# A change to a kernel

A Trainium2 kernel in raw Bass. Each change is traced through the code before it is run; then its result is given, and at the end why.

## The inputs

From the reference program:

~~~python
D_MODEL = 1024
BATCH = 1
SEQ = 256
DEPTH = 2
A_HEADS = 4
A_DK = 64
A_DV = 64
B_HEADS = 8
B_GROUPS = 2
B_HPG = B_HEADS // B_GROUPS
B_DH = 64
C_HEADS = 4
C_DH = 64
MIX_WIDTH = A_HEADS * A_DV + B_HEADS * B_DH + C_HEADS * C_DH
D_FF = 4 * D_MODEL
ROPE_THETA = 500000.0
ROT_DIM = B_DH // 4
EPS = 1e-6
NEG_BIG = -1e30
POS_BIG = 1e30
TINY = 1e-30
HGRN_CHUNK = 64
CMP_BLOCK = 32
CMP_STRIDE = 16
CMP_HIDDEN = 128
SEL_BLOCK = 64
SEL_TOPK = 16
WINDOW = 512
NSA_QBLOCK = 64
FOX_QBLOCK = 128
IN_SPLIT = (
    A_HEADS * A_DK, A_HEADS * A_DK, A_HEADS * A_DV, A_HEADS * A_DV,
    B_HEADS * B_DH,
    B_GROUPS * B_DH, B_GROUPS * B_DH,
    B_GROUPS * B_DH, B_GROUPS * B_DH,
    B_GROUPS * B_DH, B_GROUPS * B_DH,
    3 * B_HEADS,
    C_HEADS * C_DH, C_HEADS * C_DH, C_HEADS * C_DH, C_HEADS,
)
IN_WIDTH = sum(IN_SPLIT)
CTX_LEN = 256
GRID_W = 64
HALF = 0.5
D_FF_2 = 2816
N_ADA = 9
CONV_CH = 384
CONV_K = 31
N_HEADS = 8
Q_LORA = 384
KV_LORA = 256
QK_NOPE = 64
def setup_inputs(seed=0):
    out = dict(first_inputs(seed))
    for name, value in second_inputs(seed + 1).items():
        if name != "x":
            out[name + "_2"] = value
    return out
def setup_inputs(seed=0):
    import zlib
    import numpy as np
    out = dict(_drawn_inputs(seed))
    spreads = {}
    factors = {'norm1_g': 2.701,
     'hgrn_lb_logits': 4.128,
     'hgrn_onorm_g': 7.458,
     'nsa_qn_g': 8.0,
     'nsa_kn_g': 8.0,
     'nsa_cmp_pos': 8.0,
     'fox_qn_g': 8.0,
     'fox_kn_g': 8.0,
     'fox_fb': 54.104,
     'ctx_2': 8.0,
     'c_ctx_2': 3.484,
     'b_ada_2': 5.036,
     'g_ffn1_2': 8.0,
     'g_mix_2': 8.0,
     'b_dw_2': 63.257,
     'ln_g_conv_2': 64.0,
     'ln_b_conv_2': 64.0,
     'b_pw_conv_2': 50.68,
     'g_qnorm_2': 8.0,
     'w_uq_2': 4.855,
     'g_kvnorm_2': 8.0,
     'b_fourier_2': 57.067,
     'b_bgate_2': 41.358,
     'g_ffn2_2': 8.0,
     'g_final_2': 7.745}
    for name, (base, spread) in spreads.items():
        noise = np.random.default_rng([zlib.crc32(name.encode()), seed]).standard_normal(out[name].shape)
        drawn = base * np.exp(spread * noise) if base else spread * noise
        out[name] = jnp.asarray(drawn.astype(out[name].dtype))
    for name, factor in factors.items():
        out[name] = (out[name] * factor).astype(out[name].dtype)
    return out
~~~

## The kernel

This version passes the check below. Parts that the changes do not touch are left out, as marked.

~~~python
from contextlib import ExitStack
import itertools
import numpy as np
import concourse.bass as bass
from concourse import mybir
F32 = mybir.dt.float32
U32 = mybir.dt.uint32
F32R = mybir.dt.float32r
BF16 = mybir.dt.bfloat16
ALU = mybir.AluOpType
ACT = mybir.ActivationFunctionType
AX_X = mybir.AxisListType.X
P = 128
D = 1024
KT = D // P
T = 256
TT = T // P
DEPTH = 2
# ... lines 19 to 21 left out
DH = 64
# ... lines 23 to 29 left out
FF1 = 4 * D // P
# ... lines 31 to 35 left out
QH = 8
NOPE = 64
ROPE = 32
# ... lines 39 to 41 left out
COL_GROUP = 32
COL_GROUPS = 4
# ... lines 44 to 49 stand in the diff
class Segment:
    def __init__(self, pattern, chunk, times, at):
        self.pattern, self.chunk, self.times, self.at = pattern, chunk, times, at
class Group:
    def __init__(self, m, at, i, per):
        self.m, self.at, self.i, self.per = m, at, i, per
# ... lines 56 to 58 left out
        self.first, self.last = first, last
SLOTS = 4
SLOT_TILES = 8
# ... lines 62 to 73 left out
ADA_FROM = [0] + list(itertools.accumulate(ADA_QUADS))
# ... lines 75 to 78 left out
ALL_ROWS = 72 * DEPTH
ROWS_AT, ROW_STAGES = {}, (("ffn1", 0, FF2), ("ffn1_out", 0, KT), ("mrg_conv", 0, KT), ("mrg_four", 0, KT),
                           ("ffn2", 0, FF2), ("ffn2_out", 0, KT), ("ffn1", 1, FF2),
                           ("ffn1_out", 1, KT))
# ... lines 83 to 88 stand in the diff
def stream_plan():
    plan, chunk, group, split0 = {}, 0, 0, 0
    order = []
# ... lines 92 to 96 left out
        rows = (8,) if l == 0 else ()
# ... lines 98 to 104 left out
    for name, l, n, tiles, split in order:
        own = {"in_a": 1, "ffn1": 2, "ffn1_out": 3, "ffn2": 2, "ffn2_out": 3, "mrg_conv": 2,
               "mrg_four": 2}.get(name, len(tiles))
        early, shift = AHEAD.get((name, l), AHEAD.get(name, (1, 0)))
        plan[name, l] = Product(chunk, group, n, tiles, split, split0, own, early, shift)
        chunk += n * len(tiles)
# ... lines 111 to 116 stand in the diff
    return next(n for n in range(2, 2 * SLOTS + 1, 2) if n * chunks % SLOTS == 0)
def segments():
    out, seen, pos = [], {}, 0
    for lin in PLAN.values():
# ... lines 121 to 214 left out
    row, col = np.repeat(np.arange(T // 64), 64), np.tile(np.arange(64), T // 64)
# ... lines 216 to 228 left out
    rows = {}
# ... lines 230 to 296 left out
    rows = np.concatenate([a["w_ada_2"][l].T.reshape(72, P, 8, P) for l in range(DEPTH)], 0)
# ... lines 298 to 305 left out
        for which in range(2):
# ... lines 307 to 317 left out
        up = zip(tiles(a[f"w1_{name}_2"][l]), tiles(a[f"w3_{name}_2"][l]))
# ... lines 319 to 354 left out
class Semaphores:
    def __init__(self, sem):
# ... lines 357 to 363 left out
        self.ctx_in = sem("ctx_in")
        self.squares = sem("squares")
# ... lines 366 to 371 stand in the diff
        self.hn_rs = sem("hn_rs")
# ... lines 373 to 397 left out
        self.blocks = sem("blocks")
# ... lines 399 to 449 left out
        self.w_hi = sem("w_hi")
        self.w_lo = sem("w_lo")
        self.norm_value = sem("norm_value")
        self.norm_hi = sem("norm_hi")
        self.hid_lo = sem("hid_lo")
        self.split_normed = sem("split_normed")
# ... lines 456 to 458 left out
        self.mrg_lo = sem("mrg_lo")
# ... lines 460 to 464 left out
def kernel_program(nc, streams, consts, params, x_cm, ctx_cm, out_cm, blocks=(1, 2)):
    with ExitStack() as stack:
# ... lines 467 to 472 left out
        def sem(name):
            return stack.enter_context(nc.semaphore(name))
        ring_at = free[0]
        ring = [sb(f"ring{n}", [P, SLOT_TILES * P]) for n in range(SLOTS)]
        w_lo = [nc.alloc_sbuf_tensor_at(f"w_lo{n}", [P, SLOT_TILES * P], F32R, offset=ring_at + 4 * SLOT_TILES * P * n)
                for n in range(SLOTS)]
        w_hi = sb("w_hi", [P, SLOTS, SLOT_TILES * P], F32R)
        res = sb("res", [P, KT, 2 * T])
        hn_hi = sb("hn_hi", [P, KT, 2 * T], F32R)
        hn_lo = sb("hn_lo", [P, KT, 2 * T], F32R)
        hid = sb("hid", [P, FF2 * 2 * T])
        hid_at = free[0] - 4 * FF2 * 2 * T
        work_at = free[0]
        work = sb("work", [P, 14336])
        up_hi = nc.alloc_sbuf_tensor_at("up_hi", [P, FF1, T], F32R, offset=hid_at)
        up_lo = nc.alloc_sbuf_tensor_at("up_lo", [P, FF1, T], F32R, offset=work_at + 4 * 4608)
        hid_hi = nc.alloc_sbuf_tensor_at("hid_hi", [P, FF2, 2 * T], F32R, offset=hid_at)
        hid_lo_a = nc.alloc_sbuf_tensor_at("hid_lo_a", [P, FF2 - 2, 2 * T], F32R, offset=work_at + 4 * 4096)
        hid_lo_b = nc.alloc_sbuf_tensor_at("hid_lo_b", [P, 2, 2 * T], F32R, offset=work_at + 4 * 2048)
        mrg_hi = nc.alloc_sbuf_tensor_at("mrg_hi", [P, KT, 2 * T], F32R, offset=hid_at + 4 * 10 * 2 * T)
        mrg_lo = nc.alloc_sbuf_tensor_at("mrg_lo", [P, KT, 2 * T], F32R, offset=work_at + 4 * 4096)
# ... lines 494 to 503 left out
        masks_at = free[0] - 4 * P
# ... lines 505 to 510 stand in the diff
            for n in sizes:
# ... lines 512 to 523 left out
        ident, ones_d = const(0, "ident"), const(0, "ones_d")
# ... lines 525 to 545 left out
        (sm_b, pr_b, pt_b, rstd, lnb, fa_b, _, vtok_b, sg, kc, sga, mix_b, ada_row) = carve(
            work, [1024, 1024, 1024, 512, 512, 2048, 2048, 1792, 512, 512, 512, 2048, 512])
# ... lines 548 to 584 left out
        sumsq = rstd
# ... lines 586 to 588 left out
        used = [sem(f"used{s}") for s in range(SLOTS)]
        drained = [sem(f"drained{p}") for p in range(2)]
        s = Semaphores(sem)
        def turns(eng, lin, tail=0):
            per = period(lin.cpg)
            first = per if lin.chunk < SLOTS or lin.both_early else 0
            first = min(first, lin.n)
            end = (lin.n - tail) // per
            if end - first // per < 2:
                for m in range(lin.n):
                    yield Group(m, m, 0, per)
                return
            for m in range(first):
                yield Group(m, m, 0, per)
            with eng.Fori(first // per, end) as i:
                for j in range(per):
                    yield Group(i * per + j, j, i, per)
            for m in range(end * per, lin.n):
                yield Group(m, m, 0, per)
# ... lines 608 to 620 left out
        def slot_of(lin, g, c):
            return (lin.chunk + g.at * lin.cpg + c) % SLOTS
# ... lines 623 to 636 left out
        def wait_last(eng, lin):
            chunk = lin.chunk + (lin.n - 1) * lin.cpg + lin.own - 1
            eng.wait_ge(used[chunk % SLOTS], chunk // SLOTS + 1)
        def second_of(lin):
            if len(lin.split) > 1:
                return Group(0, 0, 0, period(lin.cpg)), lin.split[1]
            return Group(1, 1, 0, period(lin.cpg)), lin.split[0]
# ... lines 644 to 655 stand in the diff
                              ALU.subtract).then_inc(s.w_lo, 1)
        def first_split(split, eng, lin):
            split(eng, lin, Group(0, 0, 0, period(lin.cpg)), 0)
        def splits_ahead(split, eng, lin, g, following=None):
            for j in range(1, len(lin.split) + 1):
                split_ahead(split, eng, lin, g, j, following)
        def split_ahead(split, eng, lin, g, j, following=None):
# ... lines 663 to 673 left out
        def wait_split(pe, lin, g, c):
            pe.wait_ge(s.w_lo, split_number(lin, g, lin.split.index(c)) + 1)
        def split_product(pe, lin, g, c, dst, wait_part, x_hi, x_lo, start=True, stop=True, order=None, by_row=False):
            wait_split(pe, lin, g, c)
            slot = slot_of(lin, g, c)
            order = order or range(lin.tiles[c])
            def low_pass(k):
                if g.at == 0:
                    wait_part(0, k)
                pe.matmul(dst, w_lo[slot][:, k * P:(k + 1) * P], x_hi(k), start=(start and k == order[0]), stop=False)
            def high_passes(k):
                high = w_hi[:, slot, k * P:(k + 1) * P]
                pe.matmul(dst, high, x_hi(k), start=False, stop=False)
                if g.at == 0:
                    wait_part(1, k)
                return pe.matmul(dst, high, x_lo(k), start=False, stop=(stop and k == order[-1]))
            if by_row and g.at == 0:
                for k in order:
                    low_pass(k)
                    mm = high_passes(k)
            else:
                for k in order:
                    low_pass(k)
                for k in order:
                    mm = high_passes(k)
            mm.then_inc(used[slot_of(lin, g, c)], 1)
# ... lines 700 to 703 left out
        def parity(lin, g):
            return (lin.group + g.at) % 2
        def wait_banks(pe, lin, g):
            before = (lin.group + g.at) // 2 + g.i * (g.per // 2)
            if not (isinstance(before, int) and before == 0):
                pe.wait_ge(drained[parity(lin, g)], before)
        def wait_products(eng, lin, g):
            c = lin.own - 1
            eng.wait_ge(used[slot_of(lin, g, c)], turn_of(lin, g, c) + 1)
# ... lines 713 to 721 left out
        def modulation(l):
            return mods[:, l, :].rearrange("p (n k c) -> p n k c", n=9, k=8)
# ... lines 724 to 800 left out
        SHIFT, SCALE, GATE = (0, 3, 6), (1, 4, 7), (2, 5, 8)
        LAST_NORM = 5 * DEPTH
        OUT_LINS = [(a, l) for l in range(DEPTH) for a in ("wo", "down")] + [
            (a, l) for l in range(DEPTH) for a in ("ffn1_out", "mix_out", "ffn2_out")]
        def norm_width(n):
            return T if n < 2 * DEPTH or n >= LAST_NORM - 1 else 2 * T
        def is_split(n):
# ... lines 808 to 848 stand in the diff
                for k in range(KT):
                    pe.wait_ge(s.squares, k + 1)
                    mm = pe.matmul(mean_bank(0), ones_d, sq[:, k, 0:T], start=(k == 0), stop=(k == KT - 1))
                mm.then_inc(s.mean_sq, 1)
                return
            if is_late(n):
# ... lines 855 to 876 stand in the diff
                out.append(Unit("cmp", tt))
# ... lines 878 to 1227 left out
        MIX_PARTS = (slice(0, 2), slice(2, 6), slice(6, 8))
        def mix_part(k):
            return 1 if k < 2 else 2 if k < 6 else 3
        def mix_high(act, l, part):
            rows = MIX_PARTS[part]
            act.activation(hn_hi[:, rows, 0:T], mixt[:, rows, :], ACT.Copy).then_inc(s.mix_hi, 1)
        def mix_low(dve, l, part):
            rows = MIX_PARTS[part]
            dve.wait_ge(s.mix_hi, 3 * l + part + 1)
            dve.tensor_tensor(hn_lo[:, rows, 0:T], mixt[:, rows, :], hn_hi[:, rows, 0:T].bitcast(F32),
                              ALU.subtract).then_inc(s.mix_lo, 1)
# ... lines 1239 to 1245 stand in the diff
            dst = [bank[2 * parity(lin, at[0][0])][:, 0:w]]
            if at[1][0].m:
                dst.append(bank[2 * parity(lin, at[1][0])][:, 0:w])
                wait_banks(pe, lin, at[1][0])
            else:
                dst.append(bank[2 * parity(lin, at[0][0]) + 1][:, 0:w])
            wait_banks(pe, lin, at[0][0])
            slot = [slot_of(lin, *at[c]) for c in range(2)]
# ... lines 1254 to 1260 stand in the diff
                    pe.matmul(dst[c], w_hi[:, slot[c], k * P:(k + 1) * P], hn_hi[:, k, 0:w], start=False, stop=False)
# ... lines 1262 to 1271 stand in the diff
                if isinstance(g.m, int) and g.m < 2:
# ... lines 1273 to 1277 left out
        def hid_low(row):
            return hid_lo_a[:, row, :] if row < FF2 - 2 else hid_lo_b[:, row - FF2 + 2, :]
        def hidden_product(pe, lin, g, before, w):
            for c in range(lin.own):
                row = 8 * c
                split_product(pe, lin, g, c, bank[2 * parity(lin, g)][:, 0:w],
# ... lines 1284 to 1289 stand in the diff
                wait_banks(pe, lin, g)
                split_product(pe, lin, g, 0, bank[2 * parity(lin, g)][:, 0:T],
                              lambda part, k: pe.wait_ge((s.norm_hi, s.split_normed)[part], KT * n + k + 1),
# ... lines 1293 to 1295 left out
        def compress_pe(pe, l, m, lin, g, c):
            which, part = divmod(m, 4)
# ... lines 1298 to 1313 left out
        def block1_pe(pe, l):
# ... lines 1315 to 1389 left out
            for m in range(lin.n):
                g = Group(m, m, 0, period(1))
                wait_banks(pe, lin, g)
                split_product(pe, lin, g, 0, bank[2 * parity(lin, g)][:, 0:T],
                              lambda part, k: pe.wait_ge((s.mix_hi, s.mix_lo)[part], 3 * l + mix_part(k)),
# ... lines 1395 to 1400 stand in the diff
                    split_product(pe, lin, g, c, bank[2 * parity(lin, g)][:, 0:T],
                                  lambda part, k: pe.wait_ge(s.up_lo, FF1 * l + 8 * c + k + 1),
                                  lambda k: up_hi[:, 8 * c + k, :], lambda k: up_lo[:, 8 * c + k, :],
                                  start=(c == 0), stop=(c == lin.cpg - 1))
        def compress_row(act, l, which, lin, g, c):
            slot = slot_of(lin, g, c)
# ... lines 1407 to 1450 left out
        def block1_act(act, l):
# ... lines 1452 to 1541 left out
            for g, prev in turns_behind(act, lin):
                if prev is not None:
# ... lines 1544 to 1547 left out
                    if not (isinstance(prev.m, int) and prev.m < 2):
                        act.wait_ge(s.up_lo, prev.m + (FF1 * l - 1))
                    act.activation(tmp3[:, q, 0:T], tmp2[:, q, 0:T], ACT.Square).then_inc(s.up_v, 1)
                if g is not None:
                    splits_ahead(split_high, act, lin, g, PLAN["down", l])
# ... lines 1553 to 1558 stand in the diff
            if l < DEPTH - 1:
                return PLAN["in_t", l + 1]
            return PLAN["ffn1", 0] if 2 in blocks else None
# ... lines 1562 to 1573 left out
        def square(dve, k, c0, c1):
            dve.tensor_tensor(pr_b[:, c0:c1], res[:, k, c0:c1], res[:, k, c0:c1], ALU.mult)
            dve.drain()
            return dve.tensor_tensor(sumsq[:, c0:c1], sumsq[:, c0:c1], pr_b[:, c0:c1], ALU.add)
        def square_last(dve, c):
            t = slice(c * T, (c + 1) * T)
            dve.tensor_tensor(pr_b[:, t], res[:, KT - 1, t], res[:, KT - 1, t], ALU.mult).then_inc(s.squares, 1)
        def is_last(g):
            return isinstance(g.m, int) and g.m == KT - 1
# ... lines 1583 to 1605 stand in the diff
            if lin.split:
# ... lines 1607 to 1640 left out
        def block1_dve(dve, l):
# ... lines 1642 to 1731 left out
            if last:
                dve.wait_ge(s.ctx_in, 16)
                if 2 in blocks:
                    dve.wait_ge(s.consts2, 32)
                    dve.drain()
# ... lines 1737 to 1743 stand in the diff
                pool.wait_ge(s.blocks, 2 * l)
            pool.memset(sc_b, 0.0).then_inc(s.zeroed, 1)
            pool.wait_ge(s.zeroed, l + 1)
            pool.wait_ge(s.mean_sq, streams_before(2 * l) + 1)
# ... lines 1748 to 1750 left out
            for w in range(2):
                wait_drained(pool, PLAN["in_t", l], 14 + w)
                for g in range(2):
                    rows = slice(g * DH, g * DH + DH)
                    for h in range(2):
                        src = proj[rows, 14 + w, 16 * h:16 * h + 16 * N_CMP].rearrange("p (n l) -> p l n", l=16)
# ... lines 1757 to 1762 stand in the diff
            return 2 if l < DEPTH - 1 else 1
# ... lines 1764 to 1855 left out
        def rows_ready(dve, name, l):
# ... lines 1857 to 1873 left out
                halve_dve(dve, 1, 2)
# ... lines 1875 to 1893 stand in the diff
            dve.drain()
            for g in turns(dve, lin, tail=2):
                if lin.cpg > lin.own:
# ... lines 1897 to 1902 stand in the diff
                        t = slice(c * T, (c + 1) * T)
# ... lines 1904 to 1906 left out
                        if c == w // T - 1:
                            last.then_inc(drained[parity(lin, g)], 1)
# ... lines 1909 to 1911 left out
                for c in range(w // T):
                    t = slice(c * T, (c + 1) * T)
                    last = dve.scalar_tensor_tensor(out=res[:, g.m, t], in0=bank[2 * parity(lin, g)][:, t],
                                                    scalar=mod[:, GATE[which], g.m, c:c + 1], in1=res[:, g.m, t],
# ... lines 1916 to 1922 stand in the diff
            for j in (2, 3):
                split_ahead(split_low, dve, lin, g, j, following)
        def ffn_pe(pe, l, which):
# ... lines 1926 to 1941 stand in the diff
                    split_product(pe, lin, g, c, bank[2 * parity(lin, g) + c][:, 0:w], lambda part, k: None,
# ... lines 1943 to 1965 left out
        def after_ffn(l, which):
            if which == 0:
                return PLAN["conv_in", l]
            return PLAN["ffn1", l + 1] if l < DEPTH - 1 else None
        def ffn_dve(dve, l, which):
# ... lines 1971 to 1975 left out
            for g, prev in turns_behind(dve, lin):
                if g is not None:
                    split_ahead(split_low, dve, lin, g, 1, out)
                if prev is not None:
# ... lines 1980 to 1988 left out
                    dve.tensor_tensor(low[:, 0:w], tmp3[:, q, 0:w], hid_hi[:, prev.m, 0:w].bitcast(F32),
                                      ALU.subtract).then_inc(s.hid_lo, 1)
                if g is not None:
                    split_ahead(split_low, dve, lin, g, 2, out)
                    if lin.cpg > lin.own:
                        if l == 0 and which == 0 and isinstance(g.m, int) and g.m == 0:
                            dve.wait_ge(s.crow, 1)
# ... lines 1996 to 2002 stand in the diff
            u0 = sum(len(fourier_steps(i)) for i in range(l))
# ... lines 2004 to 2201 left out
        def key_pair(copy, eng, l, m, *how):
# ... lines 2203 to 2207 left out
            last.then_inc(drained[parity(lin, g)], 1)
        def block2_pe(pe, l):
            n = 2 * DEPTH + 3 * l
# ... lines 2211 to 2217 stand in the diff
            for m in range(lin.n):
# ... lines 2219 to 2289 left out
                    latent_values(pe, units, i - 2)
# ... lines 2291 to 2298 stand in the diff
            ffn_pe(pe, l, 2)
# ... lines 2300 to 2393 left out
        def block2_dve(dve, l):
# ... lines 2395 to 2466 left out
                between_units(branch_dve, dve, l, i)
# ... lines 2468 to 2476 stand in the diff
                pool.wait_ge(s.padded, l)
# ... lines 2478 to 2547 left out
        def _(dve):
# ... lines 2549 to 2567 left out
            else:
                dve.drain()
                for k in range(KT):
                    dve.tensor_copy(sq[:, k, 0:T], res[:, k, 0:T]).then_inc(s.final, 1)
        @block.gpsimd
        def _(pool):
            pool.wait_ge(s.consts, 32)
            for l in range(DEPTH):
# ... lines 2576 to 2587 stand in the diff
    from concourse import mybir as _mybir
# ... lines 2589 to 2604 left out
~~~

## The check

Each version is built for the chip and then run in the instruction-level simulator with its race detector on. The run must end, and the outputs must be finite and agree with the reference within bounds. A version can fail by a data race, a semaphore race, a deadlock, NaN or inf, wrong values, a read of memory that it has not written, or a refusal by the build. The simulator fills memory that was never written with NaN and refuses most reads of bytes that still belong to an earlier tile.

## Change 1, to the kernel above

~~~diff
--- before.py
+++ after.py
@@ -44,6 +44,7 @@
 class Product:
     def __init__(self, chunk, group, n, tiles, split, split0, own, early, shift):
         self.early, self.shift = early, shift
+        self.third_by_pool = False
         self.chunk, self.group, self.n, self.tiles, self.cpg = chunk, group, n, tiles, len(tiles)
         self.split, self.split0, self.own = split, split0, own
         self.both_early = (tiles[:2] == (8, 8) and split == (0, 1)) or (tiles == (8,) and split == (0,) and n > 10)
@@ -83,6 +84,9 @@
 for name, l, n in ROW_STAGES:
     ROWS_AT[name, l] = sum(ADA_CHUNKS) + sum(x[2] for x in ROW_STAGES[:len(ROWS_AT)])
 assert ROWS_AT["ffn1_out", 1] + KT - 2 == ALL_ROWS
+THIRD_BY_POOL = (("ffn1", 0), ("conv_in", 0), ("ffn2", 0), ("ffn1", 1), ("conv_in", 1))
+MEAN_BEHIND = 2
+VALUES_EARLY = 7
 AHEAD = {"in_t": (3, 1), "up": (3, 1), "down": (2, 1), ("ffn1", 0): (2, 0), ("ffn2", 0): (2, 0), ("conv_in", 0): (2, 0),
          ("ffn1", 1): (2, 0), ("conv_in", 1): (2, 0), ("ffn2", 1): (3, 1),
          ("ffn2_out", 1): (2, 1)}
@@ -111,6 +115,8 @@
         split0 += n * len(split)
         if name not in ("cmp", "ada", "uv"):
             group += n
+    for name, l in THIRD_BY_POOL:
+        plan[name, l].third_by_pool = True
     return plan
 PLAN = stream_plan()
 def period(chunks):
@@ -366,6 +372,13 @@
         self.mean_sq = sem("mean_sq")
         self.rstd = sem("rstd")
         self.row_sq = sem("row_sq")
+        self.half_out = sem("half_out")
+        self.ctx_sq = sem("ctx_sq")
+        self.ctx_ms = sem("ctx_ms")
+        self.ctx_rs = sem("ctx_rs")
+        self.ctx_v = sem("ctx_v")
+        self.ctx_hi = sem("ctx_hi")
+        self.ctx_lo = sem("ctx_lo")
         self.hn_sq = sem("hn_sq")
         self.hn_ms = sem("hn_ms")
         self.hn_ln = sem("hn_ln")
@@ -505,6 +518,10 @@
         mask_parts = nc.alloc_sbuf_tensor_at("mask_parts", [P, 2, P], BF16, offset=masks_at)
         ident_b, causal_b = mask_parts[:, 0, :], mask_parts[:, 1, :]
         sq = work[:, 4096:8192].rearrange("p (m t) -> p m t", t=2 * T)
+        mix_normed = work[:, 8192:12288].rearrange("p (m t) -> p m t", t=2 * T)
+        ctx_normed = hid[:, FF1 * T:(FF1 + KT) * T].rearrange("p (m t) -> p m t", t=T)
+        ctx_sum = hid[:, (FF1 + KT) * T:(FF1 + KT + 1) * T]
+        ctx_tmp = hid[:, (FF1 + KT + 1) * T:(FF1 + KT + 2) * T]
         bank = [stack.enter_context(nc.psum_tensor(f"bank{b}", [P, 512], F32)) for b in range(8)]
         def carve(buffer, sizes):
             at, out = 0, []
@@ -644,12 +661,17 @@
         def early_splits(split, eng, lin):
             for j in range(1, lin.early):
                 split(eng, lin, Group(0, 0, 0, period(lin.cpg)), j)
-        def split_low(eng, lin, g, j):
+        def split_low(eng, lin, g, j, third=False):
             n_split = len(lin.split)
             at = Group(g.m, g.at + j // n_split, g.i, g.per)
             c = lin.split[j % n_split]
             slot = slot_of(lin, at, c)
             number = split_number(lin, g, j)
+            if lin.third_by_pool and isinstance(number, int):
+                if number == lin.split0 + 2 and not third:
+                    return
+                if number in (lin.split0 + 2, lin.split0 + 3):
+                    eng.wait_ge(s.w_lo, number)
             eng.wait_ge(s.w_hi, number + 1)
             w = lin.tiles[c] * P
             eng.tensor_tensor(w_lo[slot][:, 0:w], ring[slot][:, 0:w], w_hi[:, slot, 0:w].bitcast(F32),
@@ -808,41 +830,69 @@
             return n < LAST_NORM
         def is_late(n):
             return n < 2 * DEPTH and n % 2 == 1
+        def is_halved(n):
+            return 2 * DEPTH < n < LAST_NORM - 1
+        def parts(n):
+            return 2 if is_halved(n) else 1
+        def means_of(n):
+            return 1 if n == 2 * DEPTH else norm_width(n) // T
+        def halved_before(n):
+            return sum(is_halved(i) for i in range(n))
+        def rows_before(n):
+            return KT * sum(parts(i) for i in range(n))
         def streams_before(n):
-            return sum(norm_width(i) // T for i in range(n))
+            return sum(means_of(i) for i in range(n))
         def squares_before(n):
             return (KT - 1) * n + streams_before(n)
         def mean_bank(c):
             return bank[7 - c][:, 0:T]
         def values_before(n):
-            return KT * (n - min(n, 2 * DEPTH) // 2)
+            return KT * sum(parts(i) for i in range(n) if not is_late(i))
+        def normed(n, c, k):
+            if n == 2 * DEPTH and c:
+                return ctx_normed[:, k, :]
+            rows = mix_normed if n == 2 * DEPTH + 2 else sq
+            return rows[:, k, c * T:(c + 1) * T]
+        def rstd_act(act, n, c):
+            t = slice(c * T, (c + 1) * T)
+            act.wait_ge(s.mean_sq, streams_before(n) + c + 1)
+            act.activation(lnb[:, t], mean_bank(c), ACT.Ln, bias=eps_col)
+            act.drain()
+            act.activation(rstd[:, t], lnb[:, t], ACT.Exp, scale=-0.5).then_inc(s.rstd, 1)
+        def shifted_high(act, n, c, k):
+            l, which = divmod(n - 2 * DEPTH, 3)
+            act.wait_ge(s.norm_value, values_before(n) + KT * c + k + 1)
+            act.activation(hn_hi[:, k, c * T:(c + 1) * T], normed(n, c, k), ACT.Identity,
+                           bias=modulation(l)[:, SHIFT[which], k, c:c + 1]).then_inc(s.norm_hi, 1)
         def norm_act(act, n, lin=None, before=None):
             w = norm_width(n)
             if n:
                 act.preload_act_table_set(LOG_EXP)
             if lin is not None:
                 early_splits(split_high, act, lin)
-                if before is not None:
+                if before is not None and not is_halved(n):
                     wait_last(act, before)
-            for c in range(w // T):
-                t = slice(c * T, (c + 1) * T)
-                act.wait_ge(s.mean_sq, streams_before(n) + c + 1)
-                act.activation(lnb[:, t], mean_bank(c), ACT.Ln, bias=eps_col)
-                act.drain()
-                act.activation(rstd[:, t], lnb[:, t], ACT.Exp, scale=-0.5).then_inc(s.rstd, 1)
             if n < 2 * DEPTH:
+                rstd_act(act, n, 0)
                 for k in range(KT):
                     act.wait_ge(s.norm_value, values_before(n) + k + 1)
                     act.activation(hn_hi[:, k, 0:w], sq[:, k, 0:w], ACT.Copy).then_inc(s.norm_hi, 1)
-            elif is_split(n):
-                l, which = divmod(n - 2 * DEPTH, 3)
-                for k in range(KT):
-                    act.wait_ge(s.norm_value, values_before(n) + k + 1)
-                    for c in range(w // T):
-                        t = slice(c * T, (c + 1) * T)
-                        last = act.activation(hn_hi[:, k, t], sq[:, k, t], ACT.Identity,
-                                              bias=modulation(l)[:, SHIFT[which], k, c:c + 1])
-                    last.then_inc(s.norm_hi, 1)
+                return
+            for c in range(parts(n)):
+                rstd_act(act, n, c)
+                if is_split(n):
+                    for k in range(KT):
+                        shifted_high(act, n, c, k)
+        def context_high(act, k):
+            act.wait_ge(s.ctx_v, k + 1)
+            act.activation(hn_hi[:, k, T:2 * T], ctx_normed[:, k, :], ACT.Identity,
+                           bias=modulation(0)[:, SHIFT[0], k, 1:2]).then_inc(s.ctx_hi, 1)
+        def context_rstd(act):
+            wait_last(act, PLAN["up", DEPTH - 1])
+            act.wait_ge(s.ctx_ms, 1)
+            act.activation(rstd[:, T:2 * T], mean_bank(1), ACT.Ln, bias=eps_col)
+            act.drain()
+            act.activation(rstd[:, T:2 * T], rstd[:, T:2 * T], ACT.Exp, scale=-0.5).then_inc(s.ctx_rs, 1)
         def norm_pe(pe, n):
             w = norm_width(n)
             if n == 0:
@@ -855,22 +905,37 @@
                 pe.wait_ge(s.squares, squares_before(n) + KT)
                 pe.matmul(mean_bank(0), ones_d, sumsq[:, 0:T], start=True, stop=True).then_inc(s.mean_sq, 1)
                 return
+            norm_mean(pe, n, 0)
+        def norm_mean(pe, n, c):
+            t = slice(c * T, (c + 1) * T)
             pe.wait_ge(s.squares, squares_before(n) + KT - 1)
-            for c in range(w // T):
-                pe.matmul(mean_bank(c), ones_d, sumsq[:, c * T:(c + 1) * T], start=True, stop=False)
-            for c in range(w // T):
-                pe.wait_ge(s.squares, squares_before(n) + KT + c)
-                pe.matmul(mean_bank(c), ones_d, pr_b[:, c * T:(c + 1) * T], start=False, stop=True).then_inc(s.mean_sq, 1)
-        def norm_low(dve, n, k):
-            w = norm_width(n)
-            dve.wait_ge(s.norm_hi, KT * n + k + 1)
+            pe.matmul(mean_bank(c), ones_d, sumsq[:, t], start=True, stop=False)
+            pe.wait_ge(s.squares, squares_before(n) + KT + c)
+            pe.matmul(mean_bank(c), ones_d, pr_b[:, t], start=False, stop=True).then_inc(s.mean_sq, 1)
+        def norm_value(dve, n, c, k):
             l, which = divmod(n - 2 * DEPTH, 3)
-            for c in range(w // T):
-                t = slice(c * T, (c + 1) * T)
-                last = dve.scalar_tensor_tensor(out=hn_lo[:, k, t], in0=sq[:, k, t],
-                                                scalar=modulation(l)[:, SHIFT[which], k, c:c + 1],
-                                                in1=hn_hi[:, k, t].bitcast(F32), op0=ALU.add, op1=ALU.subtract)
-            last.then_inc(s.split_normed, 1)
+            t = slice(c * T, (c + 1) * T)
+            dve.scalar_tensor_tensor(out=normed(n, c, k), in0=res[:, k, t], scalar=gs[:, which, k, c:c + 1],
+                                     in1=rstd[:, t], op0=ALU.mult, op1=ALU.mult).then_inc(s.norm_value, 1)
+        def norm_low(dve, n, c, k):
+            l, which = divmod(n - 2 * DEPTH, 3)
+            dve.wait_ge(s.norm_hi, rows_before(n) + KT * c + k + 1)
+            t = slice(c * T, (c + 1) * T)
+            dve.scalar_tensor_tensor(out=hn_lo[:, k, t], in0=normed(n, c, k),
+                                     scalar=modulation(l)[:, SHIFT[which], k, c:c + 1],
+                                     in1=hn_hi[:, k, t].bitcast(F32), op0=ALU.add,
+                                     op1=ALU.subtract).then_inc(s.split_normed, 1)
+        def context_value(dve, k):
+            if k == 0:
+                dve.wait_ge(s.ctx_rs, 1)
+            dve.scalar_tensor_tensor(out=ctx_normed[:, k, :], in0=res[:, k, T:2 * T], scalar=gs[:, 0, k, 1:2],
+                                     in1=rstd[:, T:2 * T], op0=ALU.mult, op1=ALU.mult).then_inc(s.ctx_v, 1)
+        def context_low(dve, k):
+            dve.wait_ge(s.ctx_hi, k + 1)
+            dve.scalar_tensor_tensor(out=hn_lo[:, k, T:2 * T], in0=ctx_normed[:, k, :],
+                                     scalar=modulation(0)[:, SHIFT[0], k, 1:2],
+                                     in1=hn_hi[:, k, T:2 * T].bitcast(F32), op0=ALU.add,
+                                     op1=ALU.subtract).then_inc(s.ctx_lo, 1)
         def units_block1(l):
             out = []
             for tt in range(TT):
@@ -1239,7 +1304,7 @@
         def input_product(pe, lin, g, c, dst, norm, w):
             def wait_part(part, k):
                 if c == 0:
-                    pe.wait_ge((s.norm_hi, s.split_normed)[part], KT * norm + k + 1)
+                    pe.wait_ge((s.norm_hi, s.split_normed)[part], rows_before(norm + 1) - KT + k + 1)
             split_product(pe, lin, g, c, dst, wait_part, normed_hi(w), normed_lo(w))
         def first_pair(pe, lin, n, w):
             at = [(Group(0, 0, 0, period(lin.cpg)), 0), second_of(lin)]
@@ -1254,7 +1319,7 @@
             for c in range(2):
                 pe.wait_ge(s.w_lo, lin.split0 + c + 1)
             for k in range(KT):
-                pe.wait_ge(s.norm_hi, KT * n + k + 1)
+                pe.wait_ge(s.norm_hi, rows_before(n) + k + 1)
                 for c in range(2):
                     pe.matmul(dst[c], w_lo[slot[c]][:, k * P:(k + 1) * P], hn_hi[:, k, 0:w],
                               start=(k == 0), stop=False)
@@ -1262,10 +1327,57 @@
             for c in range(2):
                 for k in range(KT):
                     if c == 0:
-                        pe.wait_ge(s.split_normed, KT * n + k + 1)
+                        pe.wait_ge(s.split_normed, rows_before(n) + k + 1)
                     mm = pe.matmul(dst[c], w_hi[:, slot[c], k * P:(k + 1) * P], hn_lo[:, k, 0:w],
                                    start=False, stop=(k == KT - 1))
                 mm.then_inc(used[slot[c]], 1)
+        def pair_by_halves(pe, lin, n, w):
+            g = Group(0, 0, 0, period(lin.cpg))
+            dst = [bank[2 * parity(lin, g) + j] for j in range(2)]
+            wait_banks(pe, lin, g)
+            slot = [slot_of(lin, g, j) for j in range(2)]
+            for j in range(2):
+                pe.wait_ge(s.w_lo, lin.split0 + j + 1)
+            context_first = n == 2 * DEPTH
+            order = (1, 0) if context_first else (0, 1)[0:w // T]
+            for i, c in enumerate(order):
+                t = slice(c * T, (c + 1) * T)
+                for k in range(KT):
+                    if context_first and c:
+                        pe.wait_ge(s.ctx_hi, k + 1)
+                    else:
+                        pe.wait_ge(s.norm_hi, rows_before(n) + KT * c + k + 1)
+                    for j in range(2):
+                        pe.matmul(dst[j][:, t], w_lo[slot[j]][:, k * P:(k + 1) * P], hn_hi[:, k, t],
+                                  start=(k == 0), stop=False)
+                        pe.matmul(dst[j][:, t], w_hi[:, slot[j], k * P:(k + 1) * P], hn_hi[:, k, t],
+                                  start=False, stop=False)
+                    if i == 0 and k == MEAN_BEHIND:
+                        norm_mean(pe, n, 0 if context_first else 1)
+                for k in range(KT):
+                    if context_first and c:
+                        pe.wait_ge(s.ctx_lo, k + 1)
+                    else:
+                        pe.wait_ge(s.split_normed, rows_before(n) + KT * c + k + 1)
+                    for j in range(2):
+                        mm = pe.matmul(dst[j][:, t], w_hi[:, slot[j], k * P:(k + 1) * P], hn_lo[:, k, t],
+                                       start=False, stop=(k == KT - 1))
+                        if k == KT - 1 and c == order[-1]:
+                            mm.then_inc(used[slot[j]], 1)
+        def half_product(pe, lin, g, c, dst, x_hi, x_lo, start, stop, mean=None):
+            wait_split(pe, lin, g, c)
+            slot, rows = slot_of(lin, g, c), lin.tiles[c]
+            for k in range(rows):
+                pe.matmul(dst, w_lo[slot][:, k * P:(k + 1) * P], x_hi(k), start=(start and k == 0), stop=False)
+            for k in range(rows):
+                high = w_hi[:, slot, k * P:(k + 1) * P]
+                pe.matmul(dst, high, x_hi(k), start=False, stop=False)
+                mm = pe.matmul(dst, high, x_lo(k), start=False, stop=(stop and k == rows - 1))
+                if mean is not None and k == 1:
+                    norm_mean(pe, mean, 0)
+            return mm
+        def whole_groups(lin):
+            return [Group(m, m, 0, period(lin.cpg)) for m in range(lin.n)]
         def dense_t(pe, lin, norm):
             w = norm_width(norm)
             for g in turns(pe, lin):
@@ -1284,6 +1396,28 @@
                               lambda part, k: pe.wait_ge(s.hid_lo, before + row + k + 1),
                               lambda k: hid_hi[:, row + k, 0:w], lambda k: hid_low(row + k)[:, 0:w],
                               start=(c == 0), stop=(c == lin.own - 1))
+        def hidden_by_halves(pe, lin, g, n):
+            dst = bank[2 * parity(lin, g)]
+            split_product(pe, lin, g, 0, dst[:, :], None, lambda k: hid_hi[:, k, :], lambda k: hid_low(k),
+                          start=True, stop=False)
+            for half in range(2):
+                t = slice(half * T, (half + 1) * T)
+                for c in range(1, lin.own):
+                    row = 8 * c
+                    mm = half_product(pe, lin, g, c, dst[:, t], lambda k: hid_hi[:, row + k, t],
+                                      lambda k: hid_low(row + k)[:, t], False, half == 1 and c == lin.own - 1,
+                                      n if half and c == 1 else None)
+                    if half:
+                        mm.then_inc(used[slot_of(lin, g, c)], 1)
+                    elif c == lin.own - 1:
+                        mm.then_inc(s.half_out, 1)
+        def mixed_by_halves(pe, lin, g, n):
+            dst = bank[2 * parity(lin, g)]
+            for half in range(2):
+                t = slice(half * T, (half + 1) * T)
+                mm = half_product(pe, lin, g, 0, dst[:, t], lambda k: mrg_hi[:, k, t], lambda k: mrg_lo[:, k, t],
+                                  True, True, n if half else None)
+                mm.then_inc(used[slot_of(lin, g, 0)] if half else s.half_out, 1)
         def up_pe(pe, l):
             lin, n = PLAN["up", l], 2 * l + 1
             for g in turns(pe, lin):
@@ -1395,6 +1529,9 @@
                               normed_hi(T), normed_lo(T))
             up_pe(pe, l)
             lin = PLAN["down", l]
+            if l == DEPTH - 1 and 2 in blocks:
+                pe.wait_ge(s.ctx_sq, 1)
+                pe.matmul(mean_bank(1), ones_d, ctx_sum, start=True, stop=True).then_inc(s.ctx_ms, 1)
             for g in turns(pe, lin):
                 wait_banks(pe, lin, g)
                 for c in range(lin.cpg):
@@ -1553,6 +1690,13 @@
                     if isinstance(g.m, int) and g.m == 3:
                         late_act(act, l)
             lin = PLAN["down", l]
+            if l == DEPTH - 1 and 2 in blocks:
+                context_rstd(act)
+                for g in whole_groups(lin):
+                    splits_ahead(split_high, act, lin, g, after_down(l))
+                    for k in range(2 * g.m, min(2 * g.m + 2, KT)):
+                        context_high(act, k)
+                return
             for g in turns(act, lin, tail=2):
                 splits_ahead(split_high, act, lin, g, after_down(l))
         def after_down(l):
@@ -1583,23 +1727,25 @@
         def down_to_residual(dve, l, context=False):
             lin, following = PLAN["down", l], after_down(l)
             dve.drain()
-            dve.memset(sumsq, 0.0)
+            dve.memset(sumsq[:, 0:T], 0.0)
             dve.drain()
             dve.wait_ge(s.rstd, streams_before(2 * l + 1) + 1)
-            for g in turns(dve, lin, tail=2):
+            for g in whole_groups(lin) if context else turns(dve, lin, tail=2):
                 q = parity(lin, g)
                 split_following(dve, lin, g, following)
+                if context:
+                    for k in range(2 * g.m, min(2 * g.m + 2, KT)):
+                        context_value(dve, k)
+                    for k in range(max(2 * g.m - 2, 0), min(2 * g.m, KT)):
+                        context_low(dve, k)
                 wait_products(dve, lin, g)
                 dve.tensor_tensor(tmp2[:, q, 0:T], bank[2 * q][:, 0:T], lnb[:, T:2 * T],
                                   ALU.mult).then_inc(drained[q], 1)
                 dve.drain()
                 dve.tensor_tensor(res[:, g.m, 0:T], tmp2[:, q, 0:T], res[:, g.m, 0:T], ALU.add)
-                if context and not is_last(g):
-                    square(dve, g.m, T, 2 * T)
                 dve.drain()
                 if is_last(g):
-                    for c in range(2 if context else 1):
-                        square_last(dve, c)
+                    square_last(dve, 0)
                 else:
                     square(dve, g.m, 0, T).then_inc(s.squares, 1)
         def split_following(dve, lin, g, following):
@@ -1737,7 +1883,7 @@
                     gain_dve(dve, 0, 0)
                     halve_dve(dve, 0, 0)
                     dve.drain()
-            down_to_residual(dve, l, context=last)
+            down_to_residual(dve, l, context=last and 2 in blocks)
         def block1_pool(pool, l):
             if l >= 1:
                 pool.wait_ge(s.mixa, l)
@@ -1757,6 +1903,19 @@
                         add = pos[rows, w, 16 * h:16 * h + 16].unsqueeze(2).broadcast_to([DH, 16, N_CMP])
                         last = pool.tensor_tensor(bc[rows, w, 16 * h:16 * h + 16, g, :], src, add, ALU.add)
                 last.then_inc(s.blocks, 1)
+            if l == DEPTH - 1 and 2 in blocks:
+                context_squares(pool)
+        def context_squares(pool):
+            pool.wait_ge(s.ctx_in, 16)
+            pool.wait_ge(s.squares, squares_before(2 * DEPTH - 1) + KT)
+            for k in range(KT):
+                row = res[:, k, T:2 * T]
+                last = pool.tensor_tensor(ctx_tmp if k else ctx_sum, row, row, ALU.mult)
+                pool.drain()
+                if k:
+                    last = pool.tensor_tensor(ctx_sum, ctx_sum, ctx_tmp, ALU.add)
+                    pool.drain()
+            last.then_inc(s.ctx_sq, 1)
         gs = gate_b.rearrange("p (n k c) -> p n k c", n=3, c=2)
         tmp4 = (rstd2, lnb2)
         def seqs(l):
@@ -1875,19 +2034,44 @@
             dve.drain()
         def gated_norm_dve(dve, l, which):
             n = 2 * DEPTH + 3 * l + which
-            w = norm_width(n)
             early_splits(split_low, dve, PLAN[("ffn1", "conv_in", "ffn2")[which], l])
+            dve.wait_ge(s.rstd, streams_before(n) + 1)
+            if not is_halved(n):
+                for k in range(KT):
+                    norm_value(dve, n, 0, k)
+                for k in range(KT):
+                    norm_low(dve, n, 0, k)
+                return
+            for k in range(VALUES_EARLY):
+                norm_value(dve, n, 0, k)
+            evict_half(dve, n, 1)
+            for k in range(VALUES_EARLY, KT):
+                norm_value(dve, n, 0, k)
             for k in range(KT):
-                for c in range(w // T):
-                    t = slice(c * T, (c + 1) * T)
-                    if k == 0:
-                        dve.wait_ge(s.rstd, streams_before(n) + c + 1)
-                    last = dve.scalar_tensor_tensor(out=sq[:, k, t], in0=res[:, k, t], scalar=gs[:, which, k, c:c + 1],
-                                                    in1=rstd[:, t], op0=ALU.mult, op1=ALU.mult)
-                last.then_inc(s.norm_value, 1)
+                norm_low(dve, n, 0, k)
+            dve.wait_ge(s.rstd, streams_before(n) + 2)
             for k in range(KT):
-                norm_low(dve, n, k)
-        def gated_add(dve, l, lin, which, w, following, w_next):
+                norm_value(dve, n, 1, k)
+            for k in range(KT):
+                norm_low(dve, n, 1, k)
+        def evict_half(dve, n, c):
+            l, which = divmod(n - 2 * DEPTH, 3)
+            lin, l, gate_row = ((PLAN["ffn2_out", max(l - 1, 0)], l - 1, 2), (PLAN["ffn1_out", l], l, 0),
+                                (PLAN["mix_out", l], l, 1))[which]
+            g = Group(KT - 1, KT - 1, 0, period(lin.cpg))
+            t = slice(c * T, (c + 1) * T)
+            if c:
+                wait_products(dve, lin, g)
+            else:
+                dve.wait_ge(s.half_out, halved_before(n) + 1)
+            one = dve.scalar_tensor_tensor(out=res[:, KT - 1, t], in0=bank[2 * parity(lin, g)][:, t],
+                                           scalar=modulation(l)[:, GATE[gate_row], KT - 1, c:c + 1],
+                                           in1=res[:, KT - 1, t], op0=ALU.mult, op1=ALU.add)
+            if c:
+                one.then_inc(drained[parity(lin, g)], 1)
+            dve.drain()
+            square_last(dve, c)
+        def gated_add(dve, l, lin, which, w, following, n_next):
             mod = modulation(l)
             dve.drain()
             dve.memset(sumsq, 0.0)
@@ -1897,6 +2081,9 @@
                     split_and_row(dve, l, which, lin, g, following)
                 else:
                     split_following(dve, lin, g, following)
+                if is_last(g) and is_halved(n_next):
+                    evict_half(dve, n_next, 0)
+                    continue
                 wait_products(dve, lin, g)
                 if is_last(g):
                     for c in range(w // T):
@@ -1916,7 +2103,7 @@
                                                     op0=ALU.mult, op1=ALU.add)
                 last.then_inc(drained[parity(lin, g)], 1)
                 dve.drain()
-                square(dve, g.m, 0, w_next).then_inc(s.squares, 1)
+                square(dve, g.m, 0, norm_width(n_next)).then_inc(s.squares, 1)
         def split_and_row(dve, l, which, lin, g, following):
             split_ahead(split_low, dve, lin, g, 1, following)
             row_dot(dve, lin, g, 3, row_of("ffn1_out" if which == 0 else "ffn2_out", l, g.m))
@@ -1926,16 +2113,20 @@
             n = 2 * DEPTH + 3 * l + which
             w = norm_width(n)
             lin = PLAN["ffn1" if which == 0 else "ffn2", l]
-            norm_pe(pe, n)
+            if n > 2 * DEPTH and not is_halved(n):
+                norm_pe(pe, n)
             gated_pair(pe, lin, n, w)
             lin = PLAN["ffn1_out" if which == 0 else "ffn2_out", l]
-            for g in turns(pe, lin):
+            for g in whole_groups(lin) if is_halved(n + 1) else turns(pe, lin):
                 wait_banks(pe, lin, g)
+                if is_halved(n + 1) and is_last(g):
+                    hidden_by_halves(pe, lin, g, n + 1)
+                    continue
                 hidden_product(pe, lin, g, FF2 * (2 * l + which // 2), w)
         def gated_pair(pe, lin, n, w):
             for g in turns(pe, lin):
                 if isinstance(g.m, int) and g.m == 0:
-                    first_pair(pe, lin, n, w)
+                    (pair_by_halves if n == 2 * DEPTH or is_halved(n) else first_pair)(pe, lin, n, w)
                     continue
                 wait_banks(pe, lin, g)
                 for c in range(2):
@@ -1996,7 +2187,7 @@
                         row_dot(dve, lin, g, 2, row_of("ffn1" if which == 0 else "ffn2", l, g.m))
             rows_ready(dve, "ffn1" if which == 0 else "ffn2", l)
             n = 2 * DEPTH + 3 * l + which
-            gated_add(dve, l, out, which, w, after_ffn(l, which), norm_width(n + 1))
+            gated_add(dve, l, out, which, w, after_ffn(l, which), n + 1)
         def fourier_steps(l):
             first = [(1, c, tt, gp) for c in range(seqs(l)) for tt in range(TT) for gp in range(2)]
             steps = first + [(2, g, 0, 0) for g in range(G4)]
@@ -2211,7 +2402,6 @@
             if l == 0:
                 pe.wait_ge(s.consts2, 32)
             ffn_pe(pe, l, 0)
-            norm_pe(pe, n + 1)
             w = seqs(l) * T
             gated_pair(pe, PLAN["conv_in", l], n + 1, w)
             lin = PLAN["lat_in", l]
@@ -2291,8 +2481,11 @@
             for g in turns(pe, PLAN["mrg_mla", l]):
                 branch_pe(pe, l, 2, g)
             lin = PLAN["mix_out", l]
-            for g in turns(pe, lin):
+            for g in whole_groups(lin) if is_halved(n + 2) else turns(pe, lin):
                 wait_banks(pe, lin, g)
+                if is_halved(n + 2) and is_last(g):
+                    mixed_by_halves(pe, lin, g, n + 2)
+                    continue
                 split_product(pe, lin, g, 0, bank[2 * parity(lin, g)][:, 0:w],
                               lambda part, k: pe.wait_ge(s.mrg_lo, KT * l + k + 1),
                               lambda k: mrg_hi[:, k, 0:w], lambda k: mrg_lo[:, k, 0:w], by_row=True)
@@ -2468,9 +2661,10 @@
             for g in turns(dve, PLAN["mrg_mla", l], tail=2):
                 branch_dve(dve, l, 2, g)
             rows_ready(dve, "mrg_mla", l)
-            gated_add(dve, l, PLAN["mix_out", l], 1, w, PLAN["ffn2", l],
-                      norm_width(2 * DEPTH + 3 * l + 2))
+            gated_add(dve, l, PLAN["mix_out", l], 1, w, PLAN["ffn2", l], 2 * DEPTH + 3 * l + 2)
             ffn_dve(dve, l, 2)
+        def third_low(pool, lin):
+            split_low(pool, lin, Group(0, 0, 0, period(lin.cpg)), 2, third=True)
         def pad_pool(pool, l):
             wait_all_drained(pool, PLAN["ffn1_out", l])
             if l >= 1:
@@ -2576,12 +2770,16 @@
                 block1_pool(pool, l)
             if 2 in blocks:
                 for l in range(DEPTH):
+                    third_low(pool, PLAN["ffn1", l])
                     pad_pool(pool, l)
+                    third_low(pool, PLAN["conv_in", l])
                     if seqs(l) > 1:
                         pool.wait_ge(s.w_lo, PLAN["lat_in", l].split0)
                         for g in turns(pool, PLAN["lat_in", l]):
                             split_low(pool, PLAN["lat_in", l], g, 0)
                     branches_pool(pool, l)
+                    if l < DEPTH - 1:
+                        third_low(pool, PLAN["ffn2", l])
 def kernel(**inputs):
     import numpy as _np
     import concourse.bacc as _bacc
~~~

### Trace

1. Hunks in order.
- `Product.third_by_pool`; constants `THIRD_BY_POOL`, `MEAN_BEHIND = 2`, `VALUES_EARLY = 7`; flags set in the plan.
- New semaphores `half_out`, `ctx_sq`, `ctx_ms`, `ctx_rs`, `ctx_v`, `ctx_hi`, `ctx_lo`.
- Views `mix_normed` (work 8192:12288), `ctx_normed`, `ctx_sum`, `ctx_tmp` (in `hid`).
- `split_low` leaves number `split0+2` to Pool and adds `w_lo` waits.
- Norm counters (`means_of`, `rows_before`, `values_before`) and norm code for ACT, PE and DVE, split by half.
- PE: `pair_by_halves`, `half_product`, `hidden_by_halves`, `mixed_by_halves`; a context mean into bank 6.
- ACT and DVE: the context norm inside block 1's last `down`.
- Pool: `context_squares`, `third_low`.
- DVE: `evict_half`, a new `gated_norm_dve` and a `gated_add` ending; on PE, removal of `norm_pe(pe, n + 1)`.

2. Counters. With DEPTH 2, `is_halved` holds for n = 5, 6, 7, 8. `means_of`: 1 for n = 0 to 4, 2 for 5 to 8, 1 for 9 and 10. Thus `streams_before(5) = 5` and `squares_before(5) = 35 + 5 = 40`. Norm 4 gives seven `square` increments and one `square_last(dve, 0)`, so five norms give 40. Norm 5 gives seven plus two, and `squares_before(6) = 42 + 7 = 49`. These agree. `rows_before(5) = 40` and `rows_before(6) = 56`, matching eight increments for norm 4 and sixteen for norm 5. `values_before(4) = 16` omits late norms 1 and 3, as before.

3. Does each mean still have one issuer? Norm 4: inside `pair_by_halves` at k = 2 of the context half. Norm 5: mean 0 in `hidden_by_halves`, mean 1 in the conv_in pair. Norm 6: `mixed_by_halves`, then the ffn2 pair. Norms 7 and 8: `hidden_by_halves` of ffn2_out 0 and ffn1_out 1, then their pairs. Norm 9: `n > 2 * DEPTH and not is_halved(n)` calls `norm_pe`. The removed call served only 5 and 8, both covered. For norm 8 conv_in has w = T, so `order` is `(0,)`, but `i == 0 and k == MEAN_BEHIND` still issues mean 1.

4. Does the half handshake deadlock? PE at half 1, k = 1, waits `squares_before(n) + KT`. DVE raises it in `evict_half(dve, n, 0)`, which waits only for `half_out >= halved_before(n) + 1` (1, 2, 3, 4), raised before half 1. DVE then produces seven values and waits for the last `used` in `evict_half(..., 1)`; PE needs nothing further from DVE for it. The next pair needs `norm_hi` for k = 0 to 2 before mean 1, supplied by the first three of seven values. ACT's eighth c = 0 row waits until DVE has evicted half 1, and that closes.

5. Early splits could need a slot still held. The last hidden group frees chunk 0 in `split_product`, chunks 1 and 2 in half 1. A following chunk that needs chunk 1's slot waits in `early_splits`, after `evict_half(..., 0)` has released PE. No cycle is visible; `turn_of` and `split_ahead` bodies are left out.

6. Buffers under the second half. `sq` row k is work 4096 + 512k, the same bytes as `hid_lo_a` row k. Does `norm_value` overwrite operands PE still reads? `hidden_by_halves` runs chunk 0, rows 0 to 7, at full width before any half; half 1 reads rows 8 to 21, from float 8192 up. `half_out` follows the row 0 to 7 reads. That closes. For `mix_out`, half 1 still reads `mrg_lo` (4096:8192), and n = 6 selects `mix_normed` at 8192:12288 instead. The merge branches' own scratch there is left out; their products precede `mix_out` on PE.

7. `sumsq = rstd`. ACT writes `rstd[:, 0:T]` after mean 0, while PE later reads `sumsq[:, T:2*T]` for mean 1: disjoint. ACT writes T:2T only after mean 1. `pr_b` is split the same way. In `down`, the memset is narrowed to 0:T, so the context's `rstd[:, T:2*T]` survives; `lnb[:, T:2*T]`, still a factor there, is not touched because `context_rstd` works in place in `rstd` with a drain between.

8. PSUM flags. `pair_by_halves` finishes one half in each bank before `start=True` for the other, so cleared bits affect only completed sums. `hidden_by_halves` starts once at full width and adds halves with start False. Half 0 never gets stop; the Trainium skill's PSUM page says `last_mm` has no observable effect on hardware and that hardware allows a synchronised read of a partial sum. `mixed_by_halves` starts half 1 after half 0 is complete.

9. Does DVE read a bank that PE is writing? After `half_out`, `evict_half(dve, n, 0)` reads columns 0:T of `bank[2 * parity(lin, g)]`, while PE may run the opening matmuls of half 1 into columns T:2T of that bank. The Trainium skill's PSUM page calls this a collision on hardware even at disjoint columns. Nothing orders the two. The bytes are disjoint and the sums are unaffected by address; whether the detector works by bytes or by bank is not settled by the printed lines. This stays open as the main risk.

10. Context path. `hid` holds 11264 floats; `ctx_tmp` ends at 42 × 256 = 10752, and `up_hi` ends at 8192. Pool writes `ctx_sum` after norm 3's squares, then `ctx_sq`, PE's bank 6 mean, `ctx_ms`, ACT's `ctx_rs`, DVE values. Group 0 makes values 0 and 1; group 1 makes 2 and 3 and lows 0 and 1; group 4 makes lows 6 and 7. ACT does highs 0 and 1 in group 0 after its splits. All eight rows are produced without a cycle. The gains are written by `gain_dve(dve, 0, 0)` with a drain before `down`. Pool's add chain has drains between steps, and its operands are all in SBUF.

11. `w_lo` increments by two engines. Pool waits `w_lo >= split0 + 2` before number `split0+2`; DVE waits `split0 + 3` before its next. Increments are serialised. Each of the five flagged products has one `third_low`: ffn1 and conv_in for both layers, ffn2 for layer 0. Pool's conv_in turn follows `ffn1_out` being drained, which DVE reaches without it.

12. `drained` for the last group is raised once, in the c = 1 eviction, so bank counts are unchanged. PE's first pair takes the other parity.

13. Weighing. The counts, aliases and handshakes close, and the careful row ordering in step 6 covers the hard overlap. The riskiest new access is the half-bank read of step 9; `half_out` orders its own bytes behind their writer, but not the bank against half 1. If a fault exists, that is the one met, as a PSUM bank conflict. The forecast is a pass, with that reservation.

Verdict before the run: it passes the check (chance of passing: 64 in 100).

### Result

The version failed with a data race.

~~~text
PsumBankConflict: PSUM bank conflict (core 0): DVE READ(bank2) and the earlier PE WRITE(bank2) both use PSUM bank 2, partitions 0-31, and nothing orders them: the earlier instruction is PE instruction #7099 and engine DVE is only synchronized with PE instructions through #7087.
Prior Instruction I-6472 :  PE Matmult out=[dt.float32@bank2_set+256:[[512, 128], [1, 256]]] in=[dt.float32r@hid_lo_a_66_set+4864:[[10240, 128], [1, 256]], dt.float32r@w_hi_57_set+1152:[[4096, 128], [1, 128]]] start_tensor_calc=False stop_tensor_calc=False tile_size=(128, 128) tile_position=(0, 0) 
Current Instruction I-18483 : DVE TensorScalarPtr wait:S[half_out]>=1 out=[dt.float32@res_58_set+3584:[[4096, 128], [1, 256]]] in=[dt.float32@bank2_set:[[512, 128], [1, 256]], dt.float32@mods_75_set+46:[[288, 128], [1, 1]], dt.float32@res_58_set+3584:[[4096, 128], [1, 256]]] op0=AluOpType.mult reverse0=False op1=AluOpType.add reverse1=False apply_transpose=False is_tensor_scalar_addr=False is_scalar_tensor_tensor=True is_tensor_tensor_scan=False negate_second_output=False 
~~~

## Trying a fix

Step 9 found it: evict_half, released by half_out>=1, reads bank2 columns 0:T while PE #7099 (I-6472) writes bank2+256 for half 1; DVE is ordered only through #7087. The halves need separate banks, in mixed_by_halves too; the parity's second bank is available after wait_banks.

~~~diff
--- before.py
+++ after.py
@@ -1398,13 +1398,16 @@
                               start=(c == 0), stop=(c == lin.own - 1))
         def hidden_by_halves(pe, lin, g, n):
-            dst = bank[2 * parity(lin, g)]
-            split_product(pe, lin, g, 0, dst[:, :], None, lambda k: hid_hi[:, k, :], lambda k: hid_low(k),
-                          start=True, stop=False)
+            dst = [bank[2 * parity(lin, g) + half] for half in range(2)]
+            for half in range(2):
+                t = slice(half * T, (half + 1) * T)
+                mm = half_product(pe, lin, g, 0, dst[half][:, t], lambda k: hid_hi[:, k, t],
+                                  lambda k: hid_low(k)[:, t], True, False)
+            mm.then_inc(used[slot_of(lin, g, 0)], 1)
             for half in range(2):
                 t = slice(half * T, (half + 1) * T)
                 for c in range(1, lin.own):
                     row = 8 * c
-                    mm = half_product(pe, lin, g, c, dst[:, t], lambda k: hid_hi[:, row + k, t],
-                                      lambda k: hid_low(row + k)[:, t], False, half == 1 and c == lin.own - 1,
+                    mm = half_product(pe, lin, g, c, dst[half][:, t], lambda k: hid_hi[:, row + k, t],
+                                      lambda k: hid_low(row + k)[:, t], False, c == lin.own - 1,
                                       n if half and c == 1 else None)
                     if half:
@@ -1413,8 +1416,8 @@
                         mm.then_inc(s.half_out, 1)
         def mixed_by_halves(pe, lin, g, n):
-            dst = bank[2 * parity(lin, g)]
+            dst = [bank[2 * parity(lin, g) + half] for half in range(2)]
             for half in range(2):
                 t = slice(half * T, (half + 1) * T)
-                mm = half_product(pe, lin, g, 0, dst[:, t], lambda k: mrg_hi[:, k, t], lambda k: mrg_lo[:, k, t],
+                mm = half_product(pe, lin, g, 0, dst[half][:, t], lambda k: mrg_hi[:, k, t], lambda k: mrg_lo[:, k, t],
                                   True, True, n if half else None)
                 mm.then_inc(used[slot_of(lin, g, 0)] if half else s.half_out, 1)
@@ -2065,5 +2068,5 @@
             else:
                 dve.wait_ge(s.half_out, halved_before(n) + 1)
-            one = dve.scalar_tensor_tensor(out=res[:, KT - 1, t], in0=bank[2 * parity(lin, g)][:, t],
+            one = dve.scalar_tensor_tensor(out=res[:, KT - 1, t], in0=bank[2 * parity(lin, g) + c][:, t],
                                            scalar=modulation(l)[:, GATE[gate_row], KT - 1, c:c + 1],
                                            in1=res[:, KT - 1, t], op0=ALU.mult, op1=ALU.add)
~~~

Half 1 now writes the other bank of the pair, so the half 0 eviction meets no PE write. Chunk 0 still reads rows 0 to 7 for both halves before half_out, and raises used once; drained still follows both evictions. The remaining risk is a left-out user of that second bank before mix_out, or a later fault that the first run never reached. A pass is more likely than not. Chance of passing: 77 in 100.

The patched version passed the check.

The pass confirms that separate banks remove the reported conflict; the patched version was not run on a chip. The patch cures the fault and keeps the overlap of the half 0 eviction with half 1. It gives up the full-width chunk 0 product and takes a second bank. That `wait_banks` frees this bank was partly a guess at left-out users. The `mixed_by_halves` hunk was not run alone.

## Why change 1 failed

The deciding rule stands in the Trainium skill's PSUM page and in the message: two engines on one bank and quadrant must be ordered, even at disjoint columns. Before the change, the eviction of the last group stood behind `wait_products`, which counts the group's last matmul, so PE had no write to that bank left.

A chip is exposed to harm: the page says overlapping accesses raise `PSUM_COLLISION`, and colliding reads mostly return wrong data. The actual timing there was not run.

The trace in hindsight. Step 9 found the pair but left it open: "whether the detector works by bytes or by bank is not settled by the printed lines". The step had itself cited the page's rule that disjoint columns collide. With `dst` shared by both halves and `half_out` the only wait, that made a failure the better forecast; the result shows that the check goes by bank and reports the conflict as a data race. Step 13 then said the handshakes close and forecast a pass against its own finding.

Step 8 treated the early read as allowed because partial sums may be read when synchronised. On hardware that covers the half 0 sum, not concurrent PE writes to the bank.

Step 6 is false in part: rows 8 to 21 do not all lie from float 8192 up. Rows 20 and 21 are in `hid_lo_b`, at work 2048 to 3072. They miss `sq` as well, so the conclusion holds.

To carry over. When a change lets one engine evict part of a PSUM tile while TensorE goes on with another part, check that the parts lie in different banks or quadrants, or that the later writes wait for the eviction, because a semaphore covering only the finished columns does not order the later writes to that bank.
